# A change to a kernel

A Trainium2 kernel in raw Bass. Each change is traced through the code before it is run; then its result is given, and at the end why.

## The inputs

From the reference program:

~~~python
D_MODEL = 1024
BATCH = 1
SEQ = 1024
DEPTH = 1
CHUNK = 64
WINDOW = 128
WIN_CHUNKS = WINDOW // CHUNK
A_HEADS = 8
A_KV_HEADS = 2
A_HEAD_DIM = 64
A_GROUP = A_HEADS // A_KV_HEADS
B_HEADS = 8
B_Q_RANK = 256
B_KV_RANK = 128
B_NOPE_DIM = 64
B_ROPE_DIM = 32
B_V_DIM = 64
B_QK_DIM = B_NOPE_DIM + B_ROPE_DIM
ROPE_THETA = 10000.0
Q_BLOCK = 128
D_FF = 4 * D_MODEL
N_BRANCH = 2
EPS = 1e-6
A_Q_COLS = A_HEADS * A_HEAD_DIM
A_KV_COLS = A_KV_HEADS * A_HEAD_DIM
GATE_COLS = N_BRANCH * D_MODEL
COL_SIZES = [A_Q_COLS, A_KV_COLS, A_KV_COLS, B_Q_RANK, B_KV_RANK, B_ROPE_DIM, GATE_COLS]
COL_SPLITS = [int(v) for v in np.cumsum(COL_SIZES)[:-1]]
IN_COLS = int(sum(COL_SIZES))
A_OUT = A_HEADS * A_HEAD_DIM
B_OUT = B_HEADS * B_V_DIM
kernel_name = "hybrid_swa_sink_mla_gated_block"
_drawn_inputs = setup_inputs
def setup_inputs(seed: int = 0) -> dict:
    key = jax.random.key(seed)
    ks = jax.random.split(key, 24)
    f32 = jnp.float32
    def nrm(k, shape, scale):
        return jax.random.normal(k, shape, f32) * scale
    def gain(k, dim):
        return 1.0 + 0.02 * jax.random.normal(k, (DEPTH, dim), f32)
    offs = jax.random.randint(ks[1], (BATCH, 1), 0, 64, dtype=jnp.int32) * CHUNK
    positions = (offs + jnp.arange(SEQ, dtype=jnp.int32)[None, :]).astype(jnp.int32)
    return {
        "x": nrm(ks[0], (BATCH, SEQ, D_MODEL), 1.0),
        "positions": positions,
        "g_mix": gain(ks[2], D_MODEL),
        "w_in": nrm(ks[3], (DEPTH, D_MODEL, IN_COLS), D_MODEL ** -0.5),
        "b_gate": nrm(ks[4], (DEPTH, GATE_COLS), 0.1),
        "g_qa": gain(ks[5], A_HEAD_DIM),
        "g_ka": gain(ks[6], A_HEAD_DIM),
        "sinks_a": nrm(ks[7], (DEPTH, A_HEADS), 0.5),
        "g_cq": gain(ks[8], B_Q_RANK),
        "g_ckv": gain(ks[9], B_KV_RANK),
        "w_uq": nrm(ks[10], (DEPTH, B_Q_RANK, B_HEADS * B_QK_DIM), B_Q_RANK ** -0.5),
        "w_ukv": nrm(ks[11], (DEPTH, B_KV_RANK, B_HEADS * (B_NOPE_DIM + B_V_DIM)), B_KV_RANK ** -0.5),
        "g_qb": gain(ks[12], B_QK_DIM),
        "g_kb": gain(ks[13], B_QK_DIM),
        "w_branch_a": nrm(ks[14], (DEPTH, A_OUT, D_MODEL), A_OUT ** -0.5),
        "w_branch_b": nrm(ks[15], (DEPTH, B_OUT, D_MODEL), B_OUT ** -0.5),
        "w_out": nrm(ks[16], (DEPTH, D_MODEL, D_MODEL), D_MODEL ** -0.5),
        "g_mlp": gain(ks[17], D_MODEL),
        "w_ff1": nrm(ks[18], (DEPTH, D_MODEL, D_FF), D_MODEL ** -0.5),
        "w_ff2": nrm(ks[19], (DEPTH, D_FF, D_MODEL), D_FF ** -0.5),
    }
def setup_inputs(seed=0):
    import zlib
    import numpy as np
    out = dict(_drawn_inputs(seed))
    spreads = {}
    factors = {'g_mix': 8.0,
     'b_gate': 8.0,
     'g_qa': 8.0,
     'g_ka': 8.0,
     'sinks_a': 8.0,
     'g_cq': 8.0,
     'g_ckv': 8.0,
     'g_qb': 8.0,
     'g_kb': 8.0,
     'g_mlp': 9.264}
    for name, (base, spread) in spreads.items():
        noise = np.random.default_rng([zlib.crc32(name.encode()), seed]).standard_normal(out[name].shape)
        drawn = base * np.exp(spread * noise) if base else spread * noise
        out[name] = __import__('jax').numpy.asarray(drawn.astype(out[name].dtype))
    for name, factor in factors.items():
        out[name] = (out[name] * factor).astype(out[name].dtype)
    return out
~~~

## The kernel

This version passes the check below. Parts that the changes do not touch are left out, as marked.

~~~python
from contextlib import ExitStack
import numpy as np
import concourse.bass as bass
from concourse import mybir
F32 = mybir.dt.float32
F32R = mybir.dt.float32r
I32 = mybir.dt.int32
ACT = mybir.ActivationFunctionType
ALU = mybir.AluOpType
AX = mybir.AxisListType
P = 128
S = 1024
D = 1024
T = S // P
KD = D // P
HALF = S // 2
EPS = 1e-6
A_HEADS, A_KV, A_DIM = 8, 2, 64
A_GROUP = A_HEADS // A_KV
CHUNK = 64
WIN = 3 * CHUNK
B_HEADS, NOPE, ROPE, V_DIM = 8, 64, 32, 64
QK = NOPE + ROPE
RH = ROPE // 2
B_GROUP = 2
# ... lines 26 to 29 left out
R_V, R_CQ, R_CKV, R_KR, R_END = 0, 128, 384, 512, 544
# ... lines 31 to 35 left out
SUM_SLOTS = 4
N_STAT = A_HEADS + A_KV + 3
ST_CQ, ST_CKV, ST_KR = 10, 11, 12
GROUP = 4
FF_GROUPS = D_FF // P // GROUP
MASKED = 1e30
N_A = 2 * T
N_B = B_HEADS * T
N_UNITS = N_A + N_B
# ... lines 45 to 53 left out
def build(nc, x, positions, g_mix, w_in, b_gate, g_qa, g_ka, sinks_a, g_cq, g_ckv,
# ... lines 55 to 59 left out
    with ExitStack() as ctx:
        def sem(name):
            return ctx.enter_context(nc.semaphore(name))
        def const(name, shape, dt=F32):
            return ctx.enter_context(nc.sbuf_tensor(name, shape, dt))
        ident = const("ident", [P, P])
# ... lines 66 to 96 left out
        a_sum = const("a_sum", [P, SUM_SLOTS, A_GROUP])
        a_rsum = const("a_rsum", [P, SUM_SLOTS, A_GROUP])
        b_nmax = const("b_nmax", [P, 2])
        b_sum = const("b_sum", [P, SUM_SLOTS])
        b_rsum = const("b_rsum", [P, SUM_SLOTS])
# ... lines 102 to 104 left out
        for t_ in (ident, g_mix_c, g_mlp_c, b_gate_c, g_qa_c, g_ka_c, gqk_a, g_cq_c, g_ckv_c, g_qb_c, g_kb_c,
                   gqk_b, g_qr, g_kr, sink_r, pos_i, pos_c, inv_f, minus_half, x_ss, x_ms, x_rstd, z_ss, z_ms,
                   z_rstd, b_ss, b_ms, b_rstd, cos_t, sin_t, kr_rot, a_nmax, a_sum, a_rsum, b_nmax, b_sum,
                   b_rsum, probe):
# ... lines 109 to 113 left out
        def place(name, kib, shape, dt=F32):
            pad = int(kib * 1024) - used
            with nc.sbuf_tensor("pad_" + name, [P, pad // 4], F32):
                with nc.sbuf_tensor(name, shape, dt) as t_:
                    return t_
        hT_hi = place("hT_hi", 8, [P, KD, S], F32R)
        hT_lo = place("hT_lo", 40, [P, KD, S], F32R)
# ... lines 121 to 126 left out
        Zr = place("Zr", 188, [P, T, R_END])
        gw_hi = [place(f"gw_hi{i}", 72 + 8 * i, [P, KD, P], F32R) for i in range(2)]
        gw_lo = [place(f"gw_lo{i}", 76 + 8 * i, [P, KD, P], F32R) for i in range(2)]
        gate = place("gate", 88, [P, 2 * KD, S])
        g_raw = [place(f"g_raw{i}", 152 + 4 * i, [P, KD, P]) for i in range(2)]
        k_dup = place("k_dup", 160, [P, T, A_KV, 2, A_DIM])
        rope_tmp = [place(f"rope_tmp{i}", 165 + 0.5 * i, [P, T, RH]) for i in range(6)]
        qaT = place("qaT", 8, [P, 4, S])
# ... lines 135 to 148 stand in the diff
        sqB = place("sqB", 71.25, [P, B_GROUP * (QK + NOPE + V_DIM)])
        rtmp = [place(f"rtmp{i}", 73 + 0.5 * i, [P, 4, B_GROUP, RH]) for i in range(4)]
        vB = [place(f"vB{i}", (75, 188, 202.5)[i], [P, T, B_GROUP, V_DIM]) for i in range(3)]
        qbT = [place(f"qbT{i}", (79, 24)[i], [P, B_GROUP, S]) for i in range(2)]
        kbT = [place(f"kbT{i}", (180, 32)[i], [P, B_GROUP, S]) for i in range(2)]
        q_nat = place("q_nat", 168, [P, T, B_GROUP, QK])
        k_nat = place("k_nat", 174, [P, T, B_GROUP, QK])
        yB = place("yB", 8, [P, T, B_HEADS * V_DIM])
        prB = [place(f"prB{i}", 40 + 4 * i, [P, S]) for i in range(2)]
        ptB = [place(f"ptB{i}", 48 + 4 * i, [P, T, P]) for i in range(2)]
        yT_hi = place("yT_hi", 24, [P, 8, S], F32R)
        yT_lo = place("yT_lo", 56, [P, 8, S], F32R)
# ... lines 161 to 164 left out
        gated_a = place("gated_a", 184, [P, S])
        gated_b = place("gated_b", 188, [P, S])
        merged = place("merged", 200, [P, S])
        mT_hi = place("mT_hi", 88, [P, KD, S], F32R)
        mT_lo = place("mT_lo", 120, [P, KD, S], F32R)
# ... lines 170 to 175 left out
        h2T_hi = place("h2T_hi", 88, [P, KD, S], F32R)
        h2T_lo = place("h2T_lo", 120, [P, KD, S], F32R)
# ... lines 178 to 186 left out
        PS = ctx.enter_context(nc.psum_tensor("PS", [P, 8, 512], F32))
# ... lines 188 to 217 left out
        angle_ready = sem("angle_ready")
        rope_ready = sem("rope_ready")
        aT_done = sem("aT_done")
        aT_act_ready = sem("aT_act_ready")
        aT_dve_ready = sem("aT_dve_ready")
        ka_pad_ready = sem("ka_pad_ready")
        pos_landed = sem("pos_landed")
        pos_ready = sem("pos_ready")
# ... lines 226 to 232 stand in the diff
        pt0_done = sem("pt0_done")
        pt1_done = sem("pt1_done")
        pt0_ready = sem("pt0_ready")
        pt1_ready = sem("pt1_ready")
        pv_done = sem("pv_done")
        y_ready = sem("y_ready")
# ... lines 239 to 250 left out
        yT_done = sem("yT_done")
        yT_hi_done = sem("yT_hi_done")
        yT_ready = sem("yT_ready")
# ... lines 254 to 287 left out
        def link(dve, instruction):
            steps[0] += 1
            instruction.then_inc(dve_step, 1)
            dve.wait_ge(dve_step, steps[0])
        Y_BANKS = (0, 1, 2, 3, 4, 5, 7, 6)
        A_BY_ACT = (0, 1, 2, 3, 6, 7, 8, 9, 12, 13, 14)
        A_BY_DVE = (4, 5, 10, 11, 15, 16, 17)
        def small_transposed(n):
            h = n // 6 if n < 12 else (n - 12) // 3
            j = n % 6 if n < 12 else n % 3
            cols = slice(h * HALF, (h + 1) * HALF)
            if n < 12 and j < 4:
                return qaT[:, j, cols], gqk_a[:, 0:1]
            if n < 12:
                return kaT[:, j - 4, CHUNK + h * HALF:CHUNK + (h + 1) * HALF], None
            if j < 2:
                return cqT[:, j, cols], g_cq_c[:, j:j + 1]
            return ckvT[:, cols], g_ckv_c[:, 0:1]
# ... lines 306 to 312 left out
        def bcast(ap, shape):
            return ap.to_broadcast(shape)
# ... lines 315 to 320 left out
                body(i, i == 0)
        def kind(k):
# ... lines 323 to 329 stand in the diff
            if kind(k)[0] == "A":
# ... lines 331 to 336 stand in the diff
        n_const = [0]
        block = ctx.enter_context(nc.Block())
        @block.sync
        def _(sp):
# ... lines 341 to 371 left out
            sp.wait_ge(pv_done, N_A)
# ... lines 373 to 376 left out
            def branch_loads(i, first):
                for s in range(2):
# ... lines 379 to 381 left out
                    cols = bass.ds((2 * i + s) * P, P)
# ... lines 383 to 400 left out
            def ff_loads(g, first):
                def load(n, what, j, *split):
                    for s_, v in split:
                        sp.wait_ge(s_, v)
                    if what == 1:
                        src = w1_d[:, bass.ds(g * (GROUP * P) + j * P, P)].rearrange("(k p) n -> p k n", p=P)
                        dst = raw[n % 2][:, :].rearrange("p (k n) -> p k n", n=P)
                    else:
                        src = w2_d[bass.ds(g * (GROUP * P) + j * P, P), :]
                        dst = raw[n % 2][:, :]
                    sp.dma_start(dst, src).then_inc(raw_landed[n % 2], 16)
# ... lines 412 to 425 left out
        def _(pool):
            pool.memset(ident[:, :], 0.0).then_inc(ident_ready, 1)
# ... lines 428 to 433 left out
            def split(raw_ap, hi_ap, lo_ap, hi_done, count, ready):
                pool.tensor_scalar(hi_ap, raw_ap, 1.0, 1.0, ALU.mult, ALU.mult).then_inc(hi_done, 1)
                pool.wait_ge(hi_done, count)
                pool.tensor_tensor(lo_ap, raw_ap, hi_ap, ALU.subtract).then_inc(ready, 1)
# ... lines 438 to 471 left out
                    power(z_rstd[:, 2 * i:2 * i + 2, :], z_ms[:, 2 * i:2 * i + 2, :], 2 * N_STAT, (P, 2, N_STAT)
                          ).then_inc(z_rstd_ready, 1)
            pool.wait_ge(gate_done, 2 * KD)
            pool.memset(kaT[:, :, 0:CHUNK], 0.0).then_inc(ka_pad_ready, 1)
            pool.memset(pos_row[:, 0:CHUNK], 0.0).then_inc(ka_pad_ready, 1)
            pool.wait_ge(dist_dve_done, 1)
            pool.wait_ge(dist_act_done, 1)
# ... lines 479 to 489 stand in the diff
                pool.tensor_tensor(q_nat[:, ts, :, :], q_nat[:, ts, :, :], bcast(rq, [P, 4, B_GROUP, QK]), ALU.mult
                                   ).then_inc(b_rotary, 1)
                pool.tensor_tensor(k_nat[:, ts, :, 0:NOPE], k_nat[:, ts, :, 0:NOPE],
                                   bcast(rk, [P, 4, B_GROUP, NOPE]), ALU.mult)
# ... lines 494 to 499 stand in the diff
                pool.tensor_tensor(q, q, bcast(gr, [P, 4, B_GROUP, ROPE]), ALU.mult).then_inc(b_rotary, 1)
                c4 = bcast(cos_t[:, ts, :].rearrange("p t (o c) -> p t o c", o=1), [P, 4, B_GROUP, RH])
                s4 = bcast(sin_t[:, ts, :].rearrange("p t (o c) -> p t o c", o=1), [P, 4, B_GROUP, RH])
# ... lines 503 to 505 left out
                pool.tensor_tensor(a0, q1, c4, ALU.mult)
                pool.tensor_tensor(a1, q2, s4, ALU.mult)
                pool.tensor_tensor(a2, q1, s4, ALU.mult)
                pool.tensor_tensor(a3, q2, c4, ALU.mult).then_inc(b_rotary, 1)
# ... lines 510 to 515 stand in the diff
                    pool.wait_ge(raw_landed[s], 32 * (i + 1))
                    if first:
                        pool.wait_ge(pv_done, N_UNITS - BG_UNITS)
                        pool.wait_ge(bT_done, 8 * B_HEADS // B_GROUP)
                    if not first:
                        pool.wait_ge(branch_done, 2 * (d - 1))
                    split(raw[s][:, :].rearrange("p (k n) -> p k n", n=P), bw_hi[s][:, :, :], bw_lo[s][:, :, :],
                          bw_hi_done, d + 1, bw_ready)
            unrolled(KD // 2, branch_splits)
# ... lines 525 to 531 stand in the diff
            def ff_splits(g, first):
                landed = 32 * 4 + 16 * 4 + 64 * g
                def unit(n, what, j):
# ... lines 535 to 567 left out
        def _(act):
            def load(dst, src):
                act.dma_start(dst, src).then_inc(const_in, 16)
# ... lines 571 to 587 left out
            def z_out(c, t):
# ... lines 589 to 591 left out
                act.activation(dst, PS[:, t, 0:w], ACT.Copy).then_inc(z_evac, 1)
# ... lines 593 to 623 left out
            def gate_a(i, first):
                for s in range(2):
# ... lines 626 to 632 left out
                    act.activation(sq[:, C_END:], Zr[:, u, :], ACT.Square).then_inc(z_squared, 1)
# ... lines 634 to 643 left out
            for n in A_BY_ACT:
                if n == 6:
                    act.wait_ge(pos_ready, 1)
                    for t in range(T // 2, T):
                        ins = act.activation(dist[:, t, :], pos_row[:, t * P:t * P + WIN], ACT.Abs, scale=-1.0,
                                             bias=pos_c[:, t:t + 1])
                    ins.then_inc(dist_act_done, 1)
# ... lines 651 to 658 stand in the diff
                g, p = preparation(k)
                m = T * g + p
                if p < T:
# ... lines 662 to 666 left out
                    act.activation(q_nat[:, p, :, :].rearrange("p h c -> p (h c)"), PS[:, 7, 0:B_GROUP * QK], ACT.Copy)
# ... lines 668 to 670 left out
                elif (p // 2) % 2 == 0:
                    hh, h = (p - 8) // 4, p % 2
                    act.wait_ge(bT_done, 8 * g + p - 7)
                    if g == 1 and p == 8:
                        act.wait_ge(pv_done, N_A)
                    if g >= 2 and p == 8:
                        act.wait_ge(qk_done, N_A + BG_UNITS * (g - 1))
                    act.activation(qbT[g % 2][0:QK, h, hh * HALF:(hh + 1) * HALF], PS[0:QK, 7, :], ACT.Copy,
                                   scale=gqk_b[0:QK, 0:1]).then_inc(qbT_ready, 1)
            def exps(k):
                b, m, n = kind(k)
                s = k % 2
                act.wait_ge(max_ready, k + 1)
                ss = k % SUM_SLOTS
                if k >= SUM_SLOTS:
                    act.wait_ge(y_ready, k - SUM_SLOTS + 1)
                if b == "A":
                    for g in range(A_GROUP):
                        ins = act.activation(scA[:, s, g, 0:WIN + 1], scA[:, s, g, 0:WIN + 1], ACT.Exp,
                                             bias=a_nmax[:, s, g:g + 1], accum_out=a_sum[:, ss, g:g + 1])
                    ins.then_inc(exp_done, 1)
                else:
                    if k == N_A:
                        act.wait_ge(pv_done, N_A)
                    act.activation(prB[s][:, 0:(n + 1) * P], pair(2 * s)[:, 0:(n + 1) * P], ACT.Exp,
                                   bias=b_nmax[:, s:s + 1], accum_out=b_sum[:, ss:ss + 1]).then_inc(exp_done, 1)
            def pt_first(k):
                b, m, n = kind(k)
                act.wait_ge(pt0_done, k + 1)
# ... lines 700 to 725 stand in the diff
                act.activation(mT_hi[:, d, :], merged[:, :], ACT.Copy).then_inc(mT_hi_done, 1)
            for t in range(T):
                act.wait_ge(xr_added, T + t + 1)
# ... lines 729 to 731 left out
            for n in range(2 * KD):
# ... lines 733 to 736 left out
                act.activation(h2T_hi[:, j, h * HALF:(h + 1) * HALF], PS[:, n % 8, :], ACT.Copy,
                               scale=g_mlp_c[:, j:j + 1]).then_inc(h2T_hi_done, 1)
            def ff_up(g, first):
                for j in range(GROUP):
                    act.wait_ge(up_done, 4 * g + j + 1)
                    for h in range(2):
                        cols = slice(h * HALF, (h + 1) * HALF)
                        if not (first and j == 0):
                            act.wait_ge(relu_sq_ready, 8 * g + 2 * j - 1 + h)
                        act.activation(relu_t[:, cols], PS[:, 2 * (j % 2) + h, :], ACT.Relu).then_inc(relu_ready, 1)
                    for h in range(2):
                        cols = slice(h * HALF, (h + 1) * HALF)
# ... lines 749 to 755 left out
                        act.activation(uT_hi[:, j, cols], relu_sq[:, cols], ACT.Copy).then_inc(uT_hi_done, 1)
            peeled(act, FF_GROUPS, ff_up)
        @block.tensor
        def _(pe):
            def split_products(w_hi, w_lo, x_hi, x_lo, outs, k, first, last):
                passes = ((w_hi, x_hi), (w_hi, x_lo), (w_lo, x_hi))
                ins = None
                for n, (st, mv) in enumerate(passes):
                    for o, cut in outs:
                        ins = pe.matmul(o, st, cut(mv), start=first and n == 0, stop=last and n == 2)
                return ins
            def transpose_tiles(bank, tiles, rows=P):
                ins = None
                for i, ap in enumerate(tiles):
                    ins = pe.transpose(PS[0:rows, bank, i * P:(i + 1) * P], ap, ident[:, :])
                return ins
# ... lines 772 to 778 left out
            def z_tile(c, t):
# ... lines 780 to 782 left out
                rows = slice(t * P, (t + 1) * P)
                for k in range(KD):
                    if t == 0 and k % 4 == 0:
                        pe.wait_ge(zw_ready, 2 * c + k // 4 + 1)
                    ins = split_products(hT_hi[:, k, rows], hT_lo[:, k, rows], zw_hi[c % 2][:, k, 0:w],
                                         zw_lo[c % 2][:, k, 0:w], [(PS[:, t, 0:w], lambda m: m)],
                                         k, k == 0, k == KD - 1)
                ins.then_inc(z_tile_done, 1)
# ... lines 791 to 804 left out
            def gates(i, first):
                for s in range(2):
# ... lines 807 to 810 left out
                    for k in range(KD):
                        ins = split_products(gw_hi[s][:, k, :], gw_lo[s][:, k, :], hT_hi[:, k, :], hT_lo[:, k, :],
                                             [(PS[:, 2 * s + h, :], halves[h]) for h in range(2)],
                                             k, k == 0, k == KD - 1)
                    ins.then_inc(gate_done, 1)
# ... lines 816 to 826 left out
            for h in range(2):
                ts = range(4 * h, 4 * h + 4)
# ... lines 829 to 832 left out
            for h in range(2):
                ts = range(4 * h, 4 * h + 4)
# ... lines 835 to 839 left out
            def group_step(k):
# ... lines 841 to 844 left out
                if p < T:
                    rows = slice(p * P, (p + 1) * P)
# ... lines 847 to 859 left out
                else:
# ... lines 861 to 870 left out
                    src = (q_nat, k_nat)[what]
                    transpose_tiles(7, [src[:, 4 * hh + i, h, :] for i in range(4)], QK).then_inc(bT_done, 1)
            def scores(k):
                b, m, n = kind(k)
# ... lines 875 to 877 left out
                if b == "A":
                    for g in range(A_GROUP):
                        head = A_GROUP * n + g
                        r = A_DIM * (head % 2)
                        ins = pe.matmul(PS[:, 2 * s + g % 2, 256 * (g // 2):256 * (g // 2) + WIN],
                                        qaT[r:r + A_DIM, head // 2, m * P:(m + 1) * P],
                                        kaT[r:r + A_DIM, n, m * P:m * P + WIN], start=True, stop=True)
                else:
                    gs, h = (m // B_GROUP) % 2, m % B_GROUP
                    if (k - N_A) % BG_UNITS == 0:
                        pe.wait_ge(qbT_ready, 4 * (m // B_GROUP + 1))
                        pe.wait_ge(kbT_ready, 4 * (m // B_GROUP + 1))
                    for c in range(0, (n + 1) * P, 512):
                        w = min(512, (n + 1) * P - c)
                        ins = pe.matmul(pair(2 * s)[:, c:c + w], qbT[gs][0:QK, h, n * P:(n + 1) * P],
                                        kbT[gs][0:QK, h, c:c + w], start=True, stop=True)
                ins.then_inc(qk_done, 1)
            def p_transposes(k):
                b, m, n = kind(k)
                s = k % 2
                pe.wait_ge(exp_done, k + 1)
# ... lines 899 to 906 stand in the diff
                ins.then_inc(pt0_done, 1)
                if not has_pt1(k):
                    return
# ... lines 910 to 917 stand in the diff
                                           ident[:, :])
                ins.then_inc(pt1_done, 1)
            def values(k):
                b, m, n = kind(k)
                s = k % 2
                pe.wait_ge(pt0_ready, k + 1)
                if has_pt1(k):
# ... lines 925 to 939 stand in the diff
                                        start=c == 0, stop=c == n)
                ins.then_inc(pv_done, 1)
            for k in range(N_UNITS + 2):
                if k == N_A:
# ... lines 944 to 949 left out
                if k < N_UNITS:
                    scores(k)
                    group_step(k)
                if k >= 2 and k != N_A + 1:
# ... lines 954 to 967 stand in the diff
                    d = 2 * i + s
                    pe.wait_ge(bw_ready, d + 1)
                    if not first:
# ... lines 971 to 977 stand in the diff
                                                 yT_lo[:, kk, :],
                                                 [(PS[:, 4 * s + 2 * b + h, :], halves[h]) for h in range(2)],
                                                 k, k == 0, k == 3)
                        ins.then_inc(branch_done, 1)
            peeled(pe, KD // 2, branches)
            for n in range(2 * T):
# ... lines 984 to 990 left out
                rows = slice(t * P, (t + 1) * P)
                for k in range(4 * r, 4 * r + 4):
                    if t == 0:
                        pe.wait_ge(ow_ready, k + 1)
                    ins = split_products(mT_hi[:, k, rows], mT_lo[:, k, rows], ow_hi[k][:, :], ow_lo[k][:, :],
                                         [(PS[:, 2 * (n % 4) + h, :], halves[h]) for h in range(2)],
                                         k, k == 4 * r, k == 4 * r + 3)
                ins.then_inc(o_done, 1)
# ... lines 999 to 1008 left out
            def ff(g, first):
                for j in range(GROUP):
# ... lines 1011 to 1015 left out
                    for hs in ((0,), (1,)) if first and j == 0 else ((0, 1),):
                        if first and j == 0:
                            pe.wait_ge(h2T_ready, KD * (hs[0] + 1))
                        for k in range(KD):
                            ins = split_products(w1_hi[j % 2][:, k, :], w1_lo[j % 2][:, k, :], h2T_hi[:, k, :],
# ... lines 1021 to 1023 left out
                    ins.then_inc(up_done, 1)
                for t in range(T):
                    rows = slice(t * P, (t + 1) * P)
                    if not (first and t < 2):
                        pe.wait_ge(x3_added, T * g + t - 1)
                    for j in range(GROUP):
# ... lines 1030 to 1034 left out
                        ins = split_products(uT_hi[:, j, rows], uT_lo[:, j, rows], w2_hi[j][:, :], w2_lo[j][:, :],
                                             [(PS[:, 4 + 2 * (t % 2) + h, :], halves[h]) for h in range(2)],
                                             j, j == 0, j == GROUP - 1)
                    ins.then_inc(down_done, 1)
            peeled(pe, FF_GROUPS, ff)
        @block.vector
        def _(dve):
            def x_norm_half(h):
                ts = slice(4 * h, 4 * h + 4)
                dve.wait_ge(x_squared, 4 * (h + 1))
                dve.tensor_scalar(x_ms[:, ts], x_ss[:, ts], 1.0 / D, EPS, ALU.mult, ALU.add).then_inc(x_ms_ready, 1)
# ... lines 1046 to 1049 left out
            def hT_low(h):
                cols = slice(h * HALF, (h + 1) * HALF)
                for j in range(KD):
                    dve.wait_ge(hT_hi_done, KD * h + j + 1)
                    dve.scalar_tensor_tensor(out=hT_lo[:, j, cols], in0=PS[:, x_bank(h, j), :],
                                             scalar=g_mix_c[:, j:j + 1], in1=hT_hi[:, j, cols],
                                             op0=ALU.mult, op1=ALU.subtract).then_inc(hT_ready, 1)
# ... lines 1057 to 1082 left out
            def z_sums(i, first):
# ... lines 1084 to 1092 left out
                for a, b, width in ((0, ST_CQ, A_DIM), (ST_CQ, ST_CKV, Q_RANK), (ST_CKV, ST_KR, KV_RANK),
                                    (ST_KR, N_STAT, ROPE)):
                    dve.tensor_scalar(z_ms[:, bass.ds(2 * i, 2), a:b], z_ss[:, bass.ds(2 * i, 2), a:b], 1.0 / width,
                                      EPS, ALU.mult, ALU.add).then_inc(z_ms_ready, 1)
# ... lines 1097 to 1099 left out
            def z_norms(i, first):
                for s in range(2):
# ... lines 1102 to 1107 left out
                    for c in range(2):
                        dve.tensor_tensor(k_dup[:, t, :, c, :], k, bcast(r[:, A_HEADS:ST_CQ, :], [P, A_KV, A_DIM]),
                                          ALU.mult).then_inc(z_normed, 1)
# ... lines 1111 to 1127 left out
            def small_read(n):
# ... lines 1129 to 1132 left out
                else:
                    dve.tensor_scalar(dst, PS[:, (n + 4) % 8, :], gain, None, ALU.mult).then_inc(aT_dve_ready, 1)
            dve.wait_ge(pos_landed, 16)
            dve.wait_ge(ka_pad_ready, 2)
            dve.tensor_copy(pos_row[:, CHUNK:], pos_row_i[:, :]).then_inc(pos_ready, 1)
            dve.wait_ge(pos_ready, 1)
            for n in A_BY_DVE:
                if n == 10:
                    for t in range(T // 2):
                        ins = dve.tensor_scalar(dist[:, t, :], pos_row[:, t * P:t * P + WIN], pos_c[:, t:t + 1],
# ... lines 1143 to 1149 left out
            def group_vec(k):
# ... lines 1151 to 1154 left out
                if p < T:
# ... lines 1156 to 1160 left out
                    if p == 0 and g == 1:
                        dve.wait_ge(pv_done, N_A)
                    if p == 0 and g >= 3:
                        dve.wait_ge(pv_done, N_A + BG_UNITS * (g - 2))
# ... lines 1165 to 1174 left out
                elif (p // 2) % 2 == 1:
                    hh, h = (p - 8) // 4, p % 2
                    dve.wait_ge(bT_done, 8 * g + p - 7)
                    if g >= 2 and p == 10:
                        dve.wait_ge(qk_done, N_A + BG_UNITS * (g - 1))
                    dve.tensor_copy(kbT[sl][0:QK, h, hh * HALF:(hh + 1) * HALF], PS[0:QK, 7, :]
                                    ).then_inc(kbT_ready, 1)
                if p % 4 == 3 and p < T:
                    n, ts = 2 * g + p // 4, slice(p - 3, p + 1)
                    dve.wait_ge(b_summed, 2 * (m + 1))
                    link(dve, dve.tensor_tensor(b_ss[:, ts, B_GROUP:], b_ss[:, ts, B_GROUP:],
                                                bcast(z_ss[:, ts, ST_KR:ST_KR + 1], [P, 4, B_GROUP]), ALU.add))
                    if n >= 2:
                        dve.wait_ge(b_rstd_ready, n - 1)
                    dve.tensor_scalar(b_ms[:, ts, :], b_ss[:, ts, :], 1.0 / QK, EPS, ALU.mult, ALU.add
                                      ).then_inc(b_ms_ready, 1)
            def maxima(k):
                b, m, n = kind(k)
                s = k % 2
                dve.wait_ge(qk_done, k + 1)
                if b == "A":
# ... lines 1196 to 1199 left out
                    for g in range(A_GROUP):
                        dve.scalar_tensor_tensor(out=scA[:, s, g, 0:WIN], in0=dist[:, m, :],
                                                 scalar=-SLOPES[A_GROUP * n + g],
                                                 in1=PS[:, 2 * s + g % 2, 256 * (g // 2):256 * (g // 2) + WIN],
                                                 op0=ALU.mult, op1=ALU.add)
                    link(dve, dve.tensor_copy(scA[:, s, :, WIN:WIN + 1],
                                              sink_r[:, A_GROUP * n:A_GROUP * (n + 1)].rearrange(
                                                  "p (g o) -> p g o", o=1)))
                    dve.tensor_reduce(a_nmax[:, s, :], scA[:, s, :, 0:WIN + 1], AX.X, ALU.max, negate=True
                                      ).then_inc(max_ready, 1)
                else:
                    sc = pair(2 * s)
                    link(dve, dve.memset(sc[0:CHUNK, n * P + CHUNK:(n + 1) * P], -MASKED))
                    if k - 2 >= N_A:
# ... lines 1214 to 1235 stand in the diff
                                    PS[:, 5, 0:(n - 3) * P]).then_inc(pt1_ready, 1)
            def outputs(k):
                b, m, n = kind(k)
# ... lines 1239 to 1252 stand in the diff
                    pt_second(k - 1)
                    outputs(k - 1)
                    group_vec(k)
                    continue
                if k < N_UNITS:
                    maxima(k)
                    group_vec(k)
# ... lines 1260 to 1271 stand in the diff
                    d = 2 * i + s
                    dve.wait_ge(branch_done, 2 * d + 2)
                    dve.tensor_tensor(gated_a[:, :], pair(4 * s), gate[:, d, :], ALU.mult).then_inc(gated_step, 1)
                    dve.tensor_tensor(gated_b[:, :], pair(4 * s + 2), gate[:, d + KD, :], ALU.mult
# ... lines 1276 to 1281 left out
                    dve.tensor_tensor(mT_lo[:, d, :], merged[:, :], mT_hi[:, d, :], ALU.subtract
                                      ).then_inc(mT_ready, 1)
            peeled(dve, KD // 2, merge)
            def x2_norm(t):
                if t % 4 == 0:
                    dve.wait_ge(x2_rstd_ready, t // 4 + 1)
                dve.tensor_scalar(x_norm[:, t, :], xr[:, t, :], x_rstd[:, t:t + 1], None, ALU.mult
                                  ).then_inc(x2_normed, 1)
            for n in range(2 * T):
# ... lines 1291 to 1297 left out
                if r == 1 and t % 4 == 3:
                    h = t // 4
                    ts = slice(4 * h, 4 * h + 4)
# ... lines 1301 to 1308 left out
            for n in range(2 * KD):
                h, j = n // KD, n % KD
                cols = slice(h * HALF, (h + 1) * HALF)
# ... lines 1312 to 1315 left out
            def ff_vec(g, first):
                for j in range(GROUP):
                    for h in range(2):
                        cols = slice(h * HALF, (h + 1) * HALF)
# ... lines 1320 to 1325 left out
                    for h in range(2):
                        cols = slice(h * HALF, (h + 1) * HALF)
# ... lines 1328 to 1353 left out
~~~

## The check

Each version is built for the chip and then run in the instruction-level simulator with its race detector on. The run must end, and the outputs must be finite and agree with the reference within bounds. A version can fail by a data race, a semaphore race, a deadlock, NaN or inf, wrong values, a read of memory that it has not written, or a refusal by the build. The simulator fills memory that was never written with NaN and refuses most reads of bytes that still belong to an earlier tile.

## Change 1, to the kernel above

~~~diff
--- before.py
+++ after.py
@@ -135,14 +135,13 @@
         kaT = place("kaT", 24, [P, A_KV, CHUNK + S])
         dist = place("dist", 32.5, [P, T, WIN])
         scA = place("scA", 38.5, [P, 2, A_GROUP, WIN + 2])
-        ptA_full = [place(f"ptA_full{i}", 44.75 + 4 * i, [P, A_GROUP, P]) for i in range(2)]
-        ptA_half = [place(f"ptA_half{i}", 46.75 + 4 * i, [P, A_GROUP, P]) for i in range(2)]
-        v_odd = place("v_odd", 52.75, [P, T, A_KV * A_DIM])
+        ptA = [place(f"ptA{i}", 44.75 + 2 * i, [P, 2, A_GROUP, CHUNK]) for i in range(2)]
+        v_even = place("v_even", 52.75, [P, T, A_KV * A_DIM])
         cqT = place("cqT", 56.75, [P, 2, S])
         ckvT = place("ckvT", 64.75, [P, S])
         pos_row_i = place("pos_row_i", 79, [P, S], I32)
         pos_row = place("pos_row", 83, [P, CHUNK + S])
-        yA = place("yA", 152, [P, T, A_HEADS * A_DIM])
+        yTa = place("yTa", 152, [P, 4, S])
         w_at = [68.75, 200]
         wuq = [place(f"wuq{i}", w_at[i], [P, 2, B_GROUP * QK]) for i in range(2)]
         wukv = [place(f"wukv{i}", w_at[i] + 1.5, [P, B_GROUP * (NOPE + V_DIM)]) for i in range(2)]
@@ -226,7 +225,10 @@
         dist_dve_done = sem("dist_dve_done")
         dist_act_done = sem("dist_act_done")
         dist_ready = sem("dist_ready")
-        v_odd_ready = sem("v_odd_ready")
+        v_even_ready = sem("v_even_ready")
+        rsum_ready = sem("rsum_ready")
+        p_normed = sem("p_normed")
+        y_act_ready = sem("y_act_ready")
         qk_done = sem("qk_done")
         max_ready = sem("max_ready")
         exp_done = sem("exp_done")
@@ -323,7 +325,7 @@
             return ("A", k // 2, k % 2) if k < N_A else ("B", (k - N_A) // T, T - 1 - (k - N_A) % T)
         def has_pt1(k):
             b, m, n = kind(k)
-            return m > 0 if b == "A" else n >= 4
+            return b == "A" or n >= 4
         def pt1_count(k):
             return sum(has_pt1(j) for j in range(k + 1))
         def wait_scores_read(eng, k):
@@ -331,6 +333,14 @@
                 eng.wait_ge(max_ready, k + 1)
             else:
                 eng.wait_ge(exp_done, k + 1)
+        def yT_cols(k, odd):
+            _, m, n = kind(k)
+            rows = slice(CHUNK * odd, CHUNK * odd + CHUNK)
+            return yTa[rows, 2 * n:2 * n + 2, m * P:(m + 1) * P].rearrange("p j (c q) -> p j c q", c=2)
+        def pv_cols(k, odd):
+            n = kind(k)[2]
+            rows = slice(CHUNK * n, CHUNK * n + CHUNK)
+            return PS[rows, 6, :].rearrange("p (c j e q) -> p e j c q", c=2, e=2, j=2)[:, odd]
         def preparation(k):
             g = k // BG_UNITS
             return (g, k % BG_UNITS) if g < B_HEADS // B_GROUP else None
@@ -479,11 +489,15 @@
             pool.memset(dist[0:CHUNK, :, 2 * CHUNK:WIN], MASKED).then_inc(dist_ready, 1)
             pool.memset(dist[CHUNK:P, :, 0:CHUNK], MASKED).then_inc(dist_ready, 1)
             pool.memset(dist[0:CHUNK, 0, 0:CHUNK], MASKED).then_inc(dist_ready, 1)
-            for n in range(2 * B_HEADS // B_GROUP):
-                ts = slice(4 * (n % 2), 4 * (n % 2) + 4)
+            def half(n):
+                return slice(4 * (n % 2), 4 * (n % 2) + 4)
+            def b_power(n):
+                ts = half(n)
                 pool.wait_ge(b_ms_ready, n + 1)
                 pool.wait_ge(proj_act_read, 4 * (n + 1))
                 power(b_rstd[:, ts, :], b_ms[:, ts, :], 4 * 2 * B_GROUP, (P, 4, 2 * B_GROUP)).then_inc(b_rstd_ready, 1)
+            def b_scale(n):
+                ts = half(n)
                 pool.wait_ge(b_rstd_ready, n + 1)
                 r = b_rstd[:, ts, :].rearrange("p t (h o) -> p t h o", o=1)
                 rq, rk = r[:, :, 0:B_GROUP, :], r[:, :, B_GROUP:, :]
@@ -494,6 +508,8 @@
                 kr_b = kr_rot[:, ts, :].rearrange("p t (o c) -> p t o c", o=1)
                 pool.tensor_tensor(k_nat[:, ts, :, NOPE:QK], bcast(kr_b, [P, 4, B_GROUP, ROPE]),
                                    bcast(rk, [P, 4, B_GROUP, ROPE]), ALU.mult)
+            def b_rotate(n):
+                ts = half(n)
                 q = q_nat[:, ts, :, NOPE:QK]
                 gr = g_qr[:, :].rearrange("p (a o c) -> p a o c", a=1, o=1)
                 pool.wait_ge(b_rotary, 3 * n + 1)
@@ -510,6 +526,23 @@
                 pool.wait_ge(b_rotary, 3 * n + 3)
                 pool.tensor_tensor(q1, a0, a1, ALU.subtract)
                 pool.tensor_tensor(q2, a2, a3, ALU.add).then_inc(b_normed, 1)
+            for k in range(N_A):
+                s = k % 2
+                pool.wait_ge(rsum_ready, k + 1)
+                p = scA[:, s, :, 0:WIN]
+                r = a_rsum[:, k % SUM_SLOTS, :].rearrange("p (g o) -> p g o", o=1)
+                pool.tensor_tensor(p, p, bcast(r, [P, A_GROUP, WIN]), ALU.mult).then_inc(p_normed, 1)
+                for n in range(2):
+                    if k == 4 + 4 * n:
+                        b_power(n)
+                    if k == 5 + 4 * n:
+                        b_scale(n)
+                    if k == 6 + 4 * n:
+                        b_rotate(n)
+            for n in range(2, 2 * B_HEADS // B_GROUP):
+                b_power(n)
+                b_scale(n)
+                b_rotate(n)
             def branch_splits(i, first):
                 for s in range(2):
                     d = 2 * i + s
@@ -525,7 +558,9 @@
             for k in range(8):
                 pool.wait_ge(raw_landed[k % 2], 32 * 4 + 16 * (k // 2 + 1))
                 if k == 0:
-                    pool.wait_ge(yT_done, 16)
+                    pool.wait_ge(yT_done, 8)
+                if k == 2:
+                    pool.wait_ge(yT_ready, 12)
                 if k == 4:
                     pool.wait_ge(branch_done, 2 * KD)
                 split(raw[k % 2][:, :], ow_hi[k][:, :], ow_lo[k][:, :], ow_hi_done, k + 1, ow_ready)
@@ -651,8 +686,10 @@
                 act.wait_ge(aT_done, n + 1)
                 dst, gain = small_transposed(n)
                 act.activation(dst, PS[:, (n + 4) % 8, :], ACT.Copy, scale=gain).then_inc(aT_act_ready, 1)
-            act.activation(v_odd[0:CHUNK, :, :], Zr[CHUNK:P, :, R_V:R_CQ], ACT.Copy
-                           ).then_inc(v_odd_ready, 1)
+            act.activation(v_even[0:CHUNK, 1:T, :], Zr[CHUNK:P, 0:T - 1, R_V:R_CQ], ACT.Copy
+                           ).then_inc(v_even_ready, 1)
+            act.activation(v_even[CHUNK:P, :, :], Zr[0:CHUNK, :, R_V:R_CQ], ACT.Copy
+                           ).then_inc(v_even_ready, 1)
             def q_of_a_group(k):
                 if preparation(k) is None:
                     return
@@ -700,26 +737,38 @@
                 if k >= 2:
                     act.wait_ge(pv_done, k - 1)
                 if b == "A":
-                    act.activation(ptA_full[k % 2][:, :, :].rearrange("p g q -> p (g q)"), PS[:, 4, :], ACT.Copy
+                    act.activation(ptA[k % 2][:, 0, :, :].rearrange("p g q -> p (g q)"), PS[:, 4, 0:256], ACT.Copy
                                    ).then_inc(pt0_ready, 1)
                 else:
                     w = min(n + 1, 4)
                     act.activation(ptB[k % 2][:, 0:w, :].rearrange("p k q -> p (k q)"), PS[:, 4, 0:w * P], ACT.Copy
                                    ).then_inc(pt0_ready, 1)
+            def odd_heads(k):
+                if not 0 <= k < N_A:
+                    return
+                act.wait_ge(pv_done, k + 1)
+                act.activation(yT_cols(k, 1), pv_cols(k, 1), ACT.Copy).then_inc(y_act_ready, 1)
             for k in range(N_UNITS + 1):
                 if k == N_A:
                     pt_first(k - 1)
+                    odd_heads(k - 2)
+                    odd_heads(k - 1)
                 if k < N_UNITS:
                     q_of_a_group(k)
+                if k < N_A:
+                    odd_heads(k - 2)
                 if k >= 1 and k != N_A:
                     pt_first(k - 1)
                 if k < N_UNITS:
                     exps(k)
             act.wait_ge(pv_done, N_UNITS)
-            for n in range(16):
-                j, h = n // 2, n % 2
+            act.wait_ge(y_ready, N_A)
+            for j in range(4):
+                act.activation(yT_hi[:, j, :], yTa[:, j, :], ACT.Copy).then_inc(yT_hi_done, 1)
+            for n in range(8):
+                j, h = 4 + n // 2, n % 2
                 act.wait_ge(yT_done, n + 1)
-                act.activation(yT_hi[:, j, h * HALF:(h + 1) * HALF], PS[:, Y_BANKS[n % 8], :], ACT.Copy
+                act.activation(yT_hi[:, j, h * HALF:(h + 1) * HALF], PS[:, Y_BANKS[n], :], ACT.Copy
                                ).then_inc(yT_hi_done, 1)
             with act.Fori(0, KD) as d:
                 act.wait_ge(merged_ready, d + 1)
@@ -899,8 +948,10 @@
                 if k >= 1:
                     pe.wait_ge(pt0_ready, k)
                 if b == "A":
+                    pe.wait_ge(p_normed, k + 1)
+                    own = ident[0:CHUNK, 0:CHUNK]
                     for g in range(A_GROUP):
-                        ins = pe.transpose(PS[:, 4, g * P:(g + 1) * P], scA[:, s, g, CHUNK:WIN], ident[:, :])
+                        ins = pe.transpose(PS[:, 4, g * CHUNK:(g + 1) * CHUNK], scA[0:CHUNK, s, g, 0:P], own)
                 else:
                     for c in range(min(n + 1, 4)):
                         ins = pe.transpose(PS[:, 4, c * P:(c + 1) * P], prB[s][:, c * P:(c + 1) * P], ident[:, :])
@@ -910,8 +961,9 @@
                 if pt1_count(k - 1):
                     pe.wait_ge(pt1_ready, pt1_count(k - 1))
                 if b == "A":
+                    own = ident[CHUNK:P, CHUNK:P]
                     for g in range(A_GROUP):
-                        ins = pe.transpose(PS[0:CHUNK, 5, g * P:(g + 1) * P], scA[:, s, g, 0:CHUNK], ident[:, :])
+                        ins = pe.transpose(PS[:, 5, g * CHUNK:(g + 1) * CHUNK], scA[CHUNK:P, s, g, CHUNK:WIN], own)
                 else:
                     for c in range(4, n + 1):
                         ins = pe.transpose(PS[:, 5, (c - 4) * P:(c - 3) * P], prB[s][:, c * P:(c + 1) * P],
@@ -925,15 +977,14 @@
                     pe.wait_ge(pt1_ready, pt1_count(k))
                 if k >= 1:
                     pe.wait_ge(y_ready, k)
+                    if k <= N_A:
+                        pe.wait_ge(y_act_ready, k)
                 if k == 0:
-                    pe.wait_ge(v_odd_ready, 1)
+                    pe.wait_ge(v_even_ready, 2)
                 if b == "A":
-                    v = slice(n * A_DIM, (n + 1) * A_DIM)
-                    for g in range(A_GROUP):
-                        o = PS[:, 6, g * A_DIM:(g + 1) * A_DIM]
-                        if m:
-                            pe.matmul(o, ptA_half[s][0:CHUNK, g, :], v_odd[0:CHUNK, m - 1, v], start=True, stop=False)
-                        ins = pe.matmul(o, ptA_full[s][:, g, :], Zr[:, m, v], start=m == 0, stop=True)
+                    for c, keys in enumerate((v_even[:, m, :], Zr[:, m, R_V:R_CQ])):
+                        ins = pe.matmul(PS[:, 6, 256 * c:256 * c + 256], keys,
+                                        ptA[s][:, c, :, :].rearrange("p g q -> p (g q)"), start=True, stop=True)
                 else:
                     for c in range(n + 1):
                         ins = pe.matmul(PS[:, 6, 0:V_DIM], ptB[s][:, c, :], vB[(m // B_GROUP) % 3][:, c, m % B_GROUP, :],
@@ -954,14 +1005,10 @@
                     values(k - 2)
                 if 1 <= k <= N_UNITS:
                     p_transposes(k - 1)
-            for n in range(16):
+            pe.wait_ge(y_ready, N_UNITS)
+            for n in range(8):
                 j, h = n // 2, n % 2
-                if n in (7, 8):
-                    pe.wait_ge(y_ready, N_UNITS)
-                if n >= 8:
-                    pe.wait_ge(yT_ready, n - 7)
-                src, jj = (yA, j) if j < 4 else (yB, j - 4)
-                transpose_tiles(Y_BANKS[n % 8], [src[:, 4 * h + i, jj * P:(jj + 1) * P] for i in range(4)]
+                transpose_tiles(Y_BANKS[n], [yB[:, 4 * h + i, j * P:(j + 1) * P] for i in range(4)]
                                 ).then_inc(yT_done, 1)
             def branches(i, first):
                 for s in range(2):
@@ -971,7 +1018,7 @@
                         pe.wait_ge(merged_ready, d - 1)
                     for b in range(2):
                         if first and s == 0:
-                            pe.wait_ge(yT_ready, (10, 16)[b])
+                            pe.wait_ge(yT_ready, (6, 12)[b])
                         for k in range(4):
                             kk = 4 * b + k
                             ins = split_products(bw_hi[s][:, kk, :], bw_lo[s][:, kk, :], yT_hi[:, kk, :],
@@ -1214,22 +1261,23 @@
                         dve.wait_ge(exp_done, k - 1)
                     dve.tensor_reduce(b_nmax[:, s:s + 1], sc[:, 0:(n + 1) * P], AX.X, ALU.max, negate=True
                                       ).then_inc(max_ready, 1)
+            def row_sum(k):
+                ss = k % SUM_SLOTS
+                dve.wait_ge(exp_done, k + 1)
+                if k < N_A:
+                    dve.reciprocal(a_rsum[:, ss, :], a_sum[:, ss, :]).then_inc(rsum_ready, 1)
+                else:
+                    link(dve, dve.reciprocal(b_rsum[:, ss:ss + 1], b_sum[:, ss:ss + 1]))
             def pt_second(k):
                 b, m, n = kind(k)
                 s = k % 2
-                ss = k % SUM_SLOTS
-                dve.wait_ge(exp_done, k + 1)
-                if b == "A":
-                    link(dve, dve.reciprocal(a_rsum[:, ss, :], a_sum[:, ss, :]))
-                else:
-                    link(dve, dve.reciprocal(b_rsum[:, ss:ss + 1], b_sum[:, ss:ss + 1]))
                 if not has_pt1(k):
                     return
                 dve.wait_ge(pt1_done, pt1_count(k))
                 if k >= 2:
                     dve.wait_ge(pv_done, k - 1)
                 if b == "A":
-                    dve.tensor_copy(ptA_half[s][0:CHUNK, :, :].rearrange("p g q -> p (g q)"), PS[0:CHUNK, 5, :]
+                    dve.tensor_copy(ptA[s][:, 1, :, :].rearrange("p g q -> p (g q)"), PS[:, 5, 0:256]
                                     ).then_inc(pt1_ready, 1)
                 else:
                     dve.tensor_copy(ptB[s][:, 4:n + 1, :].rearrange("p k q -> p (k q)"),
@@ -1239,14 +1287,13 @@
                 ss = k % SUM_SLOTS
                 dve.wait_ge(pv_done, k + 1)
                 if b == "A":
-                    o = yA[:, m, n * 256:(n + 1) * 256].rearrange("p (g c) -> p g c", c=A_DIM)
-                    dve.tensor_tensor(o, PS[:, 6, 0:256].rearrange("p (g c) -> p g c", c=A_DIM),
-                                      bcast(a_rsum[:, ss, :].rearrange("p (g o) -> p g o", o=1), [P, A_GROUP, A_DIM]),
-                                      ALU.mult).then_inc(y_ready, 1)
+                    dve.tensor_copy(yT_cols(k, 0), pv_cols(k, 0)).then_inc(y_ready, 1)
                 else:
                     dve.tensor_scalar(yB[:, n, m * V_DIM:(m + 1) * V_DIM], PS[:, 6, 0:V_DIM],
                                       b_rsum[:, ss:ss + 1], None, ALU.mult).then_inc(y_ready, 1)
             for k in range(N_UNITS + 2):
+                if 1 <= k <= N_A:
+                    row_sum(k - 1)
                 if k == N_A:
                     maxima(k)
                     outputs(k - 2)
@@ -1260,12 +1307,17 @@
                 if k >= 2 and k != N_A + 1:
                     outputs(k - 2)
                 if 1 <= k <= N_UNITS:
+                    if k > N_A:
+                        row_sum(k - 1)
                     pt_second(k - 1)
-            for n in range(16):
-                j, h = n // 2, n % 2
+            for j in range(4):
+                dve.wait_ge(yT_hi_done, j + 1)
+                dve.tensor_tensor(yT_lo[:, j, :], yTa[:, j, :], yT_hi[:, j, :], ALU.subtract).then_inc(yT_ready, 1)
+            for n in range(8):
+                j, h = 4 + n // 2, n % 2
                 cols = slice(h * HALF, (h + 1) * HALF)
-                dve.wait_ge(yT_hi_done, n + 1)
-                dve.tensor_tensor(yT_lo[:, j, cols], PS[:, Y_BANKS[n % 8], :], yT_hi[:, j, cols], ALU.subtract
+                dve.wait_ge(yT_hi_done, 4 + n + 1)
+                dve.tensor_tensor(yT_lo[:, j, cols], PS[:, Y_BANKS[n], :], yT_hi[:, j, cols], ALU.subtract
                                   ).then_inc(yT_ready, 1)
             def merge(i, first):
                 for s in range(2):
~~~

### Trace

1. Hunks in order:
   - Places: `ptA` and `v_even` replace the old tiles. `yTa` replaces `yA` at 152 KiB.
   - Semaphores: `v_even_ready`, `rsum_ready`, `p_normed` and `y_act_ready` are added.
   - `has_pt1` is true for every A unit. `yT_cols` and `pv_cols` are new.
   - Pool: B preparation splits into `b_power`, `b_scale` and `b_rotate`, interleaved with scaling of `scA`. The `ow` split waits change.
   - ACT: two `v_even` copies, `ptA` half 0, `odd_heads`, and the tail `yT_hi` from `yTa`.
   - PE: 64-row transposes to banks 4 and 5, wide value matmuls to bank 6, 8 tail transposes, new branch counts.
   - DVE: `row_sum` moved earlier, `ptA` half 1, `outputs` as a copy, new tail.

2. Space. `ptA[0]` is 2 KiB at 44.75 and `ptA[1]` runs 46.75 to 48.75, both below `v_even` at 52.75 to 56.75. `yTa` is 4·1024·4 = 16 KiB, 152 to 168, the extent of `yA`. `ptB`/`prB` overlap these, but `exps(16)` waits `pv_done` N_A = 16 first. Closed.

3. Do keys and queries match? The window of block m holds chunks 2m-1, 2m and 2m+1. Even query rows 0:64 take columns 0:128, chunks 2m-1 and 2m. `v_even[0:64,m]` is `Zr[64:128,m-1]` and `v_even[64:128,m]` is `Zr[0:64,m]`, the same chunks. Odd rows take columns 64:192 and `Zr[:,m]`. Each transpose is [64,128] to [128,64] with a matching 64×64 identity block. The indices agree.

4. Head mapping. Bank 6 columns are c·256 + g·64 + q, with g = 2j+e. For n=1, g=3: head 7, tile 2n+j = 3, rows 64:128. `yT_cols(k,1)` names rows 64:128 and j entries 2:4, and `pv_cols` reads rows 64:128 for n=1. Each matmul starts and stops alone on 256 columns, so no accumulation is disturbed when the second `start` clears the bank's bits.

5. Who writes `v_even[0:64,0,:]`? The first copy covers `1:T` only and the second covers rows 64:128, so nobody does under that name. `values(0)` reads it as stationary data. The bytes, 52.75 to 53.25 KiB, lie inside `hT_lo` (40 to 72 KiB), which `hT_low` wrote with finite numbers. The matching probabilities come from `dist[0:CHUNK,0,0:CHUNK]` = MASKED, so exp gives 0 and 0·finite = 0. Values are unharmed and the memory is not NaN fill. Stale bytes of another buffer are read, though, so a risk stays open if the simulator ties written bytes to their buffer.

6. Does the Pool chain deadlock? `p_transposes(k)` needs `p_normed` k+1, hence `rsum_ready` k+1 from `row_sum(k)` at the head of DVE trip k+1, hence `exps(k)` in ACT trip k. For k=6 this frees `b_rotate(0)` before PE `group_step(8)`. `b_power(0)` follows unit 4, while `b_ms_ready` 1 comes at DVE trip 3. For the second half, `b_rotate(1)` follows unit 10 and `group_step(12)` comes later. No cycle appears.

7. Is `scA` or `a_rsum` reused early? Reciprocal k writes slot k%4. DVE's trip before waited `pt1_done` of unit k-1, which follows `p_normed` k, so Pool's read of unit k-4 is over. Reuse of `scA[s]` by `maxima(k+2)` rests on unprinted waits at 1196 to 1199. `exps(k)` waits `y_ready` k-3, which follows `rsum_ready` of unit k-4, so `a_sum` is free.

8. Handover at k=16. ACT runs `pt_first(15)`, `odd_heads(14)`, `odd_heads(15)`. DVE runs `row_sum(15)`, `maxima(16)`, `outputs(14)`, `pt_second(15)`, `outputs(15)`. `values(15)` wants `y_act_ready` 15 from `odd_heads(14)`, which does not itself wait for `values(15)`. `values(16)` wants 16, the final count. The PE order here is in unprinted lines; printed counts fit.

9. Bank 6 readers. ACT has `act.wait_ge(pv_done, k + 1)` then `act.activation(yT_cols(k, 1), pv_cols(k, 1), ACT.Copy)`. DVE has `dve.wait_ge(pv_done, k + 1)` then `dve.tensor_copy(yT_cols(k, 0), pv_cols(k, 0))`. For k=0 both read PS[0:64, 6], ACT the e=1 columns and DVE the e=0 columns. For k=1 both read PS[64:128, 6]. Does anything put one behind the other? DVE's copy increments `y_ready`; before `odd_heads(k)` ACT has waited at most `y_ready` k-4 or so, in `exps(k+1)`. ACT's copy increments `y_act_ready`, which only PE waits on. Neither engine waits for the other's read of unit k.

10. Does disjointness of columns help? The Trainium skill's page on PSUM says two different engines on one bank and 32-partition quadrant at once raise `PSUM_COLLISION`, ScalarE read with VectorE read included, even at disjoint columns. Both reads cover two identical quadrants and start from one increment of `pv_done`. The old code had DVE alone on bank 6. Elsewhere the two readers are chained: the `hT_low` read waits `hT_hi_done`, and the `yT_lo` read from PSUM waits `yT_hi_done`. This pair has no such link, for units 0 to 15.

11. Writes against those reads: `values(k)` waits `y_ready` k and, through k=16, `y_act_ready` k. PE is therefore ordered with both. The gap of step 9 is solely between ACT and DVE.

12. Tail. `yT_hi_done` counts 4 + 8 = 12. The DVE wait `4 + n + 1` matches. Branch b=0 writes banks 0 and 1 after `yT_ready` 6 = 4 + 2, the two reads of those banks. b=1 waits 12. ACT waits `y_ready` N_A before reading `yTa`, and its own odd copies are long counted through `pv_done`. The `ow` destinations are not printed; waits of 8 and 12 are plausible for `yB` and `yTa`.

13. Early overwrite by `yTa` of `k_dup` (160 to 168): writes at k=1 follow `pv_done` 2, after PE's earlier transposes, since the Trainium skill's TensorE page has matmuls complete in program order. Closed.

14. Weighing. Layout, counts and the Pool interleave hold. The unwritten `v_even` corner yields zero contribution and is a lesser risk, though it would be met first if refused. The unordered ACT and DVE reads of bank 6 recur in all sixteen A units on the same quadrants. The forecast is a PSUM bank conflict; the remaining doubt is whether the detector counts read against read.

Verdict before the run: it fails with a data race (chance of passing: 36 in 100).

### Result

The version read memory that it had not written, or went out of bounds.

~~~text
RuntimeError: Attempt to read data for sbuf tensor v_even (id: 111) accessed memory that's potentially conflicting with
  - hT_lo (line 117, 
~~~

## Trying a fix

Step 5 found it: the `v_even` (id 111) bytes still owned by `hT_lo` (line 117) are most likely `v_even[0:CHUNK, 0, :]`. The message is cut after `hT_lo`. A repair must write zeros there, after the last gate matmul, and make PE's first value matmul wait for them.

~~~diff
--- before.py
+++ after.py
@@ -485,4 +485,5 @@
             pool.memset(kaT[:, :, 0:CHUNK], 0.0).then_inc(ka_pad_ready, 1)
             pool.memset(pos_row[:, 0:CHUNK], 0.0).then_inc(ka_pad_ready, 1)
+            pool.memset(v_even[0:CHUNK, 0, :], 0.0).then_inc(v_even_ready, 1)
             pool.wait_ge(dist_dve_done, 1)
             pool.wait_ge(dist_act_done, 1)
@@ -981,5 +982,5 @@
                         pe.wait_ge(y_act_ready, k)
                 if k == 0:
-                    pe.wait_ge(v_even_ready, 2)
+                    pe.wait_ge(v_even_ready, 3)
                 if b == "A":
                     for c, keys in enumerate((v_even[:, m, :], Zr[:, m, R_V:R_CQ])):
~~~

The memset follows `gate_done` 2·KD, so the gate matmuls have read `hT_lo`. It and ACT's two copies fill `v_even` without overlap, and PE waits for all three increments. Masked probabilities are 0, so zero values add nothing. No space is added. The unordered ACT and DVE reads of bank 6 from steps 9 and 10 remain and may show if the check counts reads against reads; unprinted waits at the handover and on `scA` are the other risk. Chance of passing: 73 in 100.

The patched version failed with a data race.

~~~text
PsumBankConflict: PSUM bank conflict (core 0): Activation READ(PS) and the earlier DVE READ(PS) both use PSUM bank 6, partitions 0-31, and nothing orders them: the earlier instruction is DVE instruction #194 and engine Activation is only synchronized with DVE instructions through #182. Two engines may not access one 2048-byte PSUM bank within the same 32-partition quadrant at the same time, reads included and whether or not their bytes overlap (here partitions 0-63 on DVE and 0-63 on Activation): the bank is one single-ported RAM per partition and the hardware does not arbitrate. On trn2 the NEFF runs to completion and NRT reports TRAINIUM_NC_ERROR_TYPE_PSUM_COLLISION (NRT_EXEC_COMPLETED_WITH_ERR, code 1004), a colliding read can return corrupted data and a colliding Activation or DVE write is mostly dropped; measured for every pairing of a PE write, an Activation read or write and a DVE read or write in one block, clean across quadrants and across banks. Order the two with a semaphore wait, or put them on different banks. (neuron-cc's scheduler fences such pairs, in a pass concourse
~~~

### A second try, on top of the first

The run gets past the first fault: the `v_even` refusal is gone, and the one it hid now shows. Steps 9 and 10 had found it. ACT reads `pv_cols(k, 1)` and DVE reads `pv_cols(k, 0)`, both in bank 6 on partitions 0-63 for n=0, each after only `pv_done` k+1. The message says that ACT is synchronized with DVE only through #182 while the DVE read is #194; its end is cut. Change 1 added the second reader. A repair must put one read behind the other in every A unit. Making `outputs(k)` wait for `y_act_ready` k+1 does so with an existing count: `odd_heads(k)` increments it once per unit and never needs `outputs(k)`. The tail's PSUM readers are already chained by `yT_hi_done`, and banks 4 and 5 have one reader each.

~~~diff
--- before.py
+++ after.py
@@ -1289,4 +1289,5 @@
                 dve.wait_ge(pv_done, k + 1)
                 if b == "A":
+                    dve.wait_ge(y_act_ready, k + 1)
                     dve.tensor_copy(yT_cols(k, 0), pv_cols(k, 0)).then_inc(y_ready, 1)
                 else:
~~~

DVE's read of unit k now follows ACT's, and PE's next write already waits for both. ACT reaches `odd_heads(k)` in trip k+2 after work that needs only DVE's `maxima` and `group_vec` up to that trip, which precede `outputs(k)`. At k=16, `pt_first(15)` needs `row_sum(15)`, which DVE has already issued. The new risk is a cycle through unprinted PE lines at the handover, or another hidden fault; both look smaller than the fault cured. Chance of passing: 82 in 100.

The patched version passed the check.

The pass confirms that both faults are gone under the check; the patched version was not run on a chip. The first patch cures the refused read and the second the bank conflict. The second gives up the overlap of the two bank 6 reads. Waiting for `y_ready` k+1 in `odd_heads(k)` looks possible too, untested. "Needs only DVE's `maxima` and `group_vec`" is false: `exps(k+1)` also waits `y_ready` k-2, and the `pv_done` k+1 that `odd_heads(k)` waits for needs `row_sum(k)` and `pt_second(k)`. DVE issues all of these before `outputs(k)`, so no cycle follows from the printed lines. Both uses of "A repair must" are too strong. By the code, leaving rows 0:64 out of the first value matmul at m = 0 would also avoid the unwritten bytes, and the message itself allows different banks for the two reads; neither was tried. Unit 15 is read in trip 16, not k+2.

## Why change 1 failed

Two rules decide the case. The first is the stated check: most reads of bytes that still belong to an earlier tile are refused, and this matmul's read is one of them, whatever its numerical weight. Before the change, `if m:` skipped the previous block at m = 0, so `values(0)` read no such block. The cut message names the tile and not the bytes, but the first patch wrote just `v_even[0:CHUNK, 0, :]` and made PE wait for it, and the refusal was gone.

The second is the Trainium skill's PSUM rule: two different engines may not access one bank in the same 32-partition quadrant at once, two reads included. Disjoint columns do not help. Before the change, DVE alone read bank 6 in these units, and PE waited for its `y_ready` before writing again.

On a chip the first read alone would not change results, judging by the code (not run). The residue is finite `hT_lo` data, the masked probabilities are zero, and zero times a finite value adds nothing. The second fault is different: reads that collide on a chip raise an error and can return wrong data.

The trace in hindsight. Step 5 found the exact read, then played it down on values: "Values are unharmed", with a risk left open "if the simulator ties written bytes to their buffer". The check already says that it refuses most reads of bytes belonging to an earlier tile. Step 14 then called this "a lesser risk" although it is certain in `values(0)`, and ranked the bank conflict above it. Both faults were real, and the refused read was met first.

Step 9 miscounts one wait: `exps(k+1)` waits `y_ready` k-2, not "k-4 or so". That covers units through k-3, so its finding about unit k stands. Step 14's doubt, "whether the detector counts read against read", was settled by the first try's run: it does.

To carry over. When a boundary case formerly skipped by an `if` becomes a full-width operand, check that every byte of that first block is written under the new name; a zero weight does not excuse the read in this check. When a second engine starts to read a PSUM bank in a 32-partition quadrant that another engine reads, order it against that reader as well as the writer, or move one read to another bank or quadrant.
